# A change to a kernel

A Trainium2 kernel in raw Bass. Each change is traced through the code before it is run; then its result is given, and at the end why.

## The inputs

From the reference program:

~~~python
D_MODEL = 1024
BATCH = 1
SEQ = 256
DEPTH = 2
DEC_BATCH = 8
DEC_SEQ = 8
PAST_LEN = 2048
PAGE_SIZE = 128
POOL_GROUPS = 4
POOL_GROUP_DIM = 128
POOL_WIDTH = POOL_GROUPS * POOL_GROUP_DIM
POOL_WINDOWS = (2, 4, 8, 16)
POOL_BUF = max(POOL_WINDOWS) - 1
POOL_OUT_GROUP = D_MODEL // POOL_GROUPS
CONV_WIDTH = 512
CONV_KERNEL = 31
CONV_BUF = CONV_KERNEL - 1
DN_HEADS = 4
DN_DK = 128
DN_DV = 128
DN_QK = DN_HEADS * DN_DK
DN_V = DN_HEADS * DN_DV
QKV_WIDTH = 2 * DN_QK + DN_V
SHORT_KERNEL = 4
SHORT_BUF = SHORT_KERNEL - 1
CHUNK = 64
N_BRANCH = 3
POOL_OFF = 0
CONV_A_OFF = POOL_OFF + POOL_WIDTH
CONV_B_OFF = CONV_A_OFF + CONV_WIDTH
QKV_OFF = CONV_B_OFF + CONV_WIDTH
Z_OFF = QKV_OFF + QKV_WIDTH
DNA_OFF = Z_OFF + DN_V
DNB_OFF = DNA_OFF + DN_HEADS
GATE_OFF = DNB_OFF + DN_HEADS
IN_COLS = GATE_OFF + N_BRANCH * D_MODEL
D_FF = 2816
N_EXPERTS = 8
TOP_K = 2
D_FF_EXPERT = 1408
N_DENSE = (DEPTH + 1) // 2
N_MOE = DEPTH // 2
DEEPNORM_ALPHA = (2 * DEPTH) ** 0.25
~~~

The reference program's inputs, by name, type and shape:

~~~text
x_prompt: float32 [1, 256, 1024]
x_sample: float32 [8, 8, 1024]
state_pool: float32 [2, 8, 15, 512]
state_conv: float32 [2, 8, 30, 512]
state_qkv_conv: float32 [2, 8, 3, 1536]
state_delta: float32 [2, 8, 4, 128, 128]
w_in: float32 [2, 1024, 6664]
w_pool: float32 [2, 4, 128, 256]
pool_scale: float32 [2, 1024]
w_dw: float32 [2, 31, 512]
b_dw: float32 [2, 512]
conv_ln_g: float32 [2, 512]
conv_ln_b: float32 [2, 512]
w_conv_out: float32 [2, 512, 1024]
w_short: float32 [2, 4, 1536]
a_log: float32 [2, 4]
dt_bias: float32 [2, 4]
dn_norm_g: float32 [2, 128]
w_dn_out: float32 [2, 512, 1024]
w_out: float32 [2, 1024, 1024]
ln1_g: float32 [2, 1024]
ln1_b: float32 [2, 1024]
ffn_wg: float32 [1, 1024, 2816]
ffn_wu: float32 [1, 1024, 2816]
ffn_wd: float32 [1, 2816, 1024]
w_router: float32 [1, 1024, 8]
b_router: float32 [1, 8]
moe_wg: float32 [1, 8, 1024, 1408]
moe_wu: float32 [1, 8, 1024, 1408]
moe_wd: float32 [1, 8, 1408, 1024]
ln2_g: float32 [2, 1024]
ln2_b: float32 [2, 1024]
~~~

## The kernel

This version passes the check below. Parts that the changes do not touch are left out, as marked.

~~~python
import numpy as np
DEPTH, D, SEQ, NSEQ, TS = 2, 1024, 256, 8, 8
T = SEQ + NSEQ * TS
KT = D // 128
H = 4
CK, SK_, PB = 31, 4, 15
CB, SB = CK - 1, SK_ - 1
FT = 11
NE = 8
CAP = 128
ALPHA = (2 * DEPTH) ** 0.25
CHUNK = 64
# ... lines 13 to 30 left out
MG, MU, MD = 8, 8, FT
# ... lines 32 to 35 left out
PAR = {}
# ... lines 37 to 42 left out
CON = {}
# ... lines 44 to 51 left out
def build(nc, io):
# ... lines 53 to 56 left out
    ALU, ACT, AX = mybir.AluOpType, mybir.ActivationFunctionType, mybir.AxisListType
    ctx = ExitStack()
    with ctx:
        base = (nc.sbuf_base + 31) // 32 * 32
        def size(shape):
            return (int(np.prod(shape[1:])) * 4 + 31) // 32 * 32
        def lay(at, *plan):
            out = []
            for name, shape, dt in plan:
                assert base + at + size(shape) <= nc.sbuf_usable_end, (name, base + at + size(shape))
                out.append(nc.alloc_sbuf_tensor_at(name, shape, dt, offset=base + at))
                at += size(shape)
            return out + [at]
# ... lines 70 to 91 left out
        (qxp, qxs, qh, qT, kT, vT, Z, S, oT, tp, ts, TEMP) = lay(
            max(E1, E2), ("qxp", [128, 2, SB + SEQ], f32), ("qxs", [128, 2, NSEQ, SB + TS], f32),
            ("qh", [128, 12, NSEQ, SB], f32),
            ("qT", [128, H, T], f32), ("kT", [128, H, T], f32), ("vT", [128, H, T], f32), ("Z", [128, H, T], f32),
            ("S", [128, H, 128], f32), ("oT", [128, H, T], f32),
            ("tp", [128, 12, SB], f32), ("ts", [128, 12, NSEQ, SB], f32))
# ... lines 98 to 103 left out
        (vblk, _) = lay(E3 - size([1, 2, T]) - 4 * size([1, H, 128]), ("vblk", [64, NSEQ, 128], f32))
        (pw, _) = lay(max(E1, E2), ("pw", [128, 2, PB + SEQ], f32))
# ... lines 106 to 111 left out
        (gexp, _) = lay(HT, ("gexp", [128, NE, 128], f32))
# ... lines 113 to 115 left out
        (yh0, yl0, yh1, rk, rc, _) = lay(ACC + size([128, KT, T]), ("yh0", [128, D], f32r), ("yl0", [128, D], f32r),
                                         ("yh1", [128, D], f32r), ("rk", [128, 5, 3, NE], f32), ("rc", [128, 2, 3, NE, NE], f32))
        (yl1, _) = lay(SQAT, ("yl1", [128, D], f32r))
        assert size([1, D]) <= size([1, KT, NE]) + size([1, NE]) + size([1, 2, T]) + size([1, T])
        yh, yl = (yh0, yh1), (yl0, yl1)
        (sqx, _) = lay(sum(size(s) for s in ([1, NCON], [1, DEPTH, NPAR], [1, KT, T])), ("sqx", [128, KT, T], f32))
        XS = sum(size(s) for s in ([1, NCON], [1, DEPTH, NPAR], [1, KT, T]))
        (xeh, xel, xth, xtl, hTh, hTl, PT, Pm, E7) = lay(
            XS, ("xeh", [128, 2, KT, 2 * CAP], f32r), ("xel", [128, KT, 2 * CAP], f32r),
            ("xth", [128, 3, D], f32r), ("xtl", [128, 3, D], f32r),
            ("hTh", [128, FT, CAP], f32r), ("hTl", [128, FT, CAP], f32r),
# ... lines 127 to 132 stand in the diff
            return ctx.enter_context(nc.semaphore(name))
        def C(name, rows=128):
            o, w = CON[name]
            return con[0:rows, o:o + w]
        def ones(rows=128, n=128):
            return C("ones", rows).broadcast_to([rows, n])
        def picked(i):
            o, _ = CON["pick"]
# ... lines 141 to 143 left out
        def P(l, name, i=0):
            o, _ = PAR[name]
# ... lines 146 to 175 left out
        f_hhi, f_hlo, acc_init = sem("f_hhi"), sem("f_hlo"), sem("acc_init")
# ... lines 177 to 180 left out
        pos_done, flag_made, gate_made = sem("pos_done"), sem("flag_made"), sem("gate_made")
        xt_mm, xt_act, xt_dve = sem("xt_mm"), sem("xt_act"), sem("xt_dve")
        m_raw = [sem(f"m_raw{i}") for i in range(MRAW)]
# ... lines 184 to 189 stand in the diff
        m_yhi, m_ylo, m_sc, m_acc = sem("m_yhi"), sem("m_ylo"), sem("m_sc"), sem("m_acc")
        acc_ready = sem("acc_ready")
        block = ctx.enter_context(nc.Block())
        def rows(t):
            return 128 if t < 2 else 64
# ... lines 195 to 199 left out
        FIRST = [sum(len(groups_of(v)) for v in range(u)) for u in range(NU)]
# ... lines 201 to 203 left out
        def bank_free(eng, l, g):
            n = l * len(GROUPS) + g - 4
            if n >= 0:
                eng.wait_ge(*evicted(*divmod(n, len(GROUPS))))
# ... lines 208 to 260 left out
        def mwidth(i):
            return FUNIT if i < MG + MU else D
        def m_rest(n):
# ... lines 264 to 270 stand in the diff
        STEPS = []
        def whole(u):
# ... lines 273 to 329 left out
        def _(sp):
# ... lines 331 to 337 left out
            def load_experts(l):
                lo, hi = e_range(l)
                with sp.Fori(lo, hi) as e:
                    for i in range(FU):
                        sp.wait_ge(f_lo, e * FU + (i + 1))
                        k = KT if i < 2 * FT else FT
                        if l == 0:
                            o = i * UNIT if i < 2 * FT else 2 * FT * UNIT + (i - 2 * FT) * FUNIT
                            src = io["w_ffn"][bass.ds(e, 1), :, o:o + k * 128].rearrange("e p n -> p (e n)")
                            dst = fraw[:, i % 5, 0:k * 128]
                        else:
# ... lines 349 to 353 left out
                            src = w[:, o:o + k * n].rearrange("p (k n) -> p k n", n=n)[:, :, 128 * c:128 * c + 128]
                            dst = fraw[:, i % 5, 0:k * 128].rearrange("p (k n) -> p k n", n=128)
                        sp.dma_start(dst, src).then_inc(fraw_in[i % 5], 16)
            sp.dma_start(X[:, 0:4, :], io["x"][:, 0:4, :]).then_inc(xa_in, 16)
            for l in range(DEPTH):
                load_block(l, 0)
                if l == 0:
                    sp.dma_start(X[:, 4:8, :], io["x"][:, 4:8, :]).then_inc(xb_in, 16)
# ... lines 362 to 366 left out
                if l == 0:
                    for dst, src in ((con[:, :], io["con"]), (wrt[:, :, :], io["w_router"]), (brt[:, :], io["b_router"])):
                        sp.dma_start(dst, src).then_inc(con_in, 16)
                for dst, src in ((wab[:, :, :], io["w_ab"][l]), (cxs[:, :, :, :], io["st_conv"][l]),
                                 (pxs[:, :, :, :], io["st_pool"][l])):
                    sp.dma_start(dst, src).then_inc(state_in, 16)
                for b in range(2, NB):
                    load_block(l, b)
                    if b == (U_G + 20) // 2:
# ... lines 376 to 378 left out
                        for dst, src in ((io["o_conv_p"][l], cxp[:, :, SEQ:]), (io["o_conv_s"][l], cxs[:, :, :, :]),
                                         (io["o_pool_p"][l], pxp[:, :, SEQ:]), (io["o_pool_s"][l], pxs[:, :, :, :]),
                                         (io["o_qkv_p"][l], tp[:, :, :]), (io["o_qkv_s"][l], ts[:, :, :, :])):
                            sp.dma_start(dst, src).then_inc(out_done, 16)
# ... lines 383 to 408 left out
            for m in range(0, KT, 2):
                sp.wait_ge(aff_done, shifts(DEPTH, 1) - KT + m + 2)
                sp.dma_start(io["y"][:, m:m + 2, :], X[:, m:m + 2, :]).then_inc(out_done, 16)
            sp.wait_ge(out_done, (NOUT * DEPTH + KT // 2) * 16)
        @block.gpsimd
        def _(pool):
            def expert_rests(l):
                with pool.Fori(*e_range(l)) as e:
                    for i in range(FU):
                        w = UNIT if i < 2 * FT else FUNIT
                        pool.wait_ge(f_hi, e * FU + (i + 1))
                        pool.tensor_tensor(fl[:, i % 3, 0:w], fraw[:, i % 5, 0:w],
                                           fh[:, i % 3, 0:w].bitcast(f32), ALU.subtract).then_inc(f_lo, 1)
# ... lines 422 to 429 left out
            def tap(l, i, k):
                if k == 0:
                    return
                n = tap_at(l, i, k)
                pool.wait_ge(tap_made, n)
# ... lines 435 to 441 stand in the diff
                    r = rows(t)
                    pool.tensor_tensor(xs[0:r, t, :], xtl[0:r, t, :].bitcast(f32), xth[0:r, t, :].bitcast(f32),
                                       ALU.add).then_inc(tok_sum, 1)
                pool.dma_start(x_tok[0:1, :], xg[64:65, 2, :]).then_inc(tok_out, 16)
                for t in range(3):
                    pool.wait_ge(tok_sum, t + 1)
# ... lines 448 to 461 stand in the diff
                    pool.wait_ge(split_lo, x_split(l))
                for z in (cxp[:, :, 0:CB], pxp[:, :, 0:PB], qxp[:, :, 0:SB], ab[:, :, :]):
                    pool.memset(z, 0.0).then_inc(hist_zero, 1)
                for kind, x in STEPS:
                    if kind == "ptap":
                        tap(l, *x)
                    elif kind == "unit" and x > U_WO:
# ... lines 469 to 472 left out
                        pool.tensor_tensor(rstd[:, :], X[:, 0, :] if m == 1 else rstd[:, :], X[:, m, :], ALU.add)\
                            .then_inc(xsum, 1)
                if l == 0:
                    expert_rests(l)
# ... lines 477 to 484 stand in the diff
                        sums(f_dev, 8 + 8 * (1 + NE), fsum, 0)
                pool.sem_inc(acc_summed, 1)
        @block.scalar
        def _(act):
            steps = [0]
            def link(ins):
                steps[0] += 1
                ins.then_inc(ach, 1)
                act.wait_ge(ach, steps[0])
            def head(n):
# ... lines 495 to 501 left out
                act.activation(Wh[:, n % 3, :], raw[:, b % 3, u % 2, :], ACT.Copy).then_inc(w_hi, 1)
            def unit(l, u):
# ... lines 504 to 506 left out
                bank = gbank(l, FIRST[u])
                pr, sa = bank[:, 0:SEQ], bank[:, SEQ:T].rearrange("p (b t) -> p b t", b=NSEQ)
                if u < U_AB:
# ... lines 510 to 520 left out
                    act.activation(ts[:, u, :, :], sa[:, :, TS - SB:TS], ACT.Copy).then_inc(tails_done, 1)
                    act.activation(qxp[:, u % 2, SB:], pr, ACT.Copy)
                    act.activation(qxs[:, u % 2, :, SB:], sa, ACT.Copy).then_inc(evict_act, 1)
                elif u < U_POOL:
                    i = (u - U_AB) // 2
                    if (u - U_AB) % 2 == 0:
                        act.activation(cxp[:, i, CB:], pr, ACT.Copy, scale=0.5)
                        act.activation(cxs[:, i, :, CB:], sa, ACT.Copy, scale=0.5).then_inc(evict_act, 1)
                    else:
                        if i:
                            act.wait_ge(glu_done, l * 4 + i)
                        act.activation(std[:, :], bank[:, 0:T], ACT.Tanh, scale=0.5).then_inc(evict_act, 1)
                elif u < U_Z:
                    act.activation(pxp[:, u - U_POOL, PB:], pr, ACT.Copy)
                    act.activation(pxs[:, u - U_POOL, :, PB:], sa, ACT.Copy).then_inc(evict_act, 1)
                elif u < U_G:
# ... lines 537 to 540 left out
                    act.activation(sq[:, i % 2, :], bank[:, 0:T], ACT.Tanh, scale=0.5).then_inc(evict_act, 1)
                else:
                    act.activation(G[:, u - U_G, :], bank[:, 0:T], ACT.Tanh, scale=0.5).then_inc(evict_act, 1)
# ... lines 544 to 557 left out
            def tap(l, i, k):
# ... lines 559 to 564 left out
                dst = cacc[:, i, :] if k == 0 else G[:, 20 + n % 4, :]
# ... lines 566 to 576 left out
            def qact(l, i):
                dst = (qT, kT, vT)[i // 4][:, i % 4, :]
# ... lines 579 to 581 left out
                act.activation(yb[:, i % 2, :], dst, ACT.Tanh, scale=0.5).then_inc(qt_done, 1)
                if i < 8:
# ... lines 584 to 586 left out
                    act.activation(sq[:, i % 2, :], dst, ACT.Square).then_inc(sqr_done, 1)
# ... lines 588 to 590 left out
            def ab_part(l, stage):
                if stage == 0:
                    act.wait_ge(ab_made, l + 1)
                    act.activation(std[0:8, :], PS[6][0:8, 0:T], ACT.Copy).then_inc(ab_moved, 1)
# ... lines 595 to 605 left out
            def ln(l, w):
                k, n0 = 8, ln_at(l, w)
                src = (None, X, acc)[w]
# ... lines 609 to 612 left out
                for m in range(k):
                    act.wait_ge(ln_cent, n0 + m + 1)
                    act.activation(sqx[:, m, :], src[:, m, :], ACT.Square).then_inc(ln_sq, 1)
# ... lines 616 to 618 left out
                if (l, w) == (DEPTH - 1, 2):
                    for m in range(k):
                        act.wait_ge(ln_norm, n0 + m + 1)
                        act.activation(X[:, m, :], X[:, m, :], ACT.Identity, bias=P(l, "ln2_b", m)).then_inc(aff_done, 1)
# ... lines 623 to 649 left out
            def dsplit(l):
                act.wait_ge(unit_done, l * NU + U_YP)
                for i in range(4):
                    act.wait_ge(d_made, l * 8 + 2 * i + 2)
                    act.activation(Xh[:, 4 + i, :], dif[:, i, :], ACT.Copy).then_inc(split_hi, 1)
            def csplit(l):
                for m in range(4):
                    act.wait_ge(csilu, l * 4 + m + 1)
                    act.activation(Xh[:, m, :], cacc[:, m, :], ACT.Copy, scale=0.5).then_inc(split_hi, 1)
            def delta(l, t, name):
# ... lines 660 to 687 left out
                elif name == "NT":
                    act.activation(NT[0:r, :, 0:r], b4[0:r], ACT.Copy).then_inc(inc, 1)
                elif name == "u":
                    if t < 2:
                        act.activation(uu[:, :, :], b4, ACT.Copy).then_inc(inc, 1)
                    else:
                        act.activation(uu[:, :, 0:r], b4, ACT.Copy).then_inc(inc, 1)
                elif name == "w":
                    act.activation(wT[:, :, 0:r], b4, ACT.Copy).then_inc(inc, 1)
                elif name == "v":
                    act.activation(vn[0:r, :, :], b[0:r, :].rearrange("p (h n) -> p h n", h=H), ACT.Copy).then_inc(inc, 1)
# ... lines 699 to 710 left out
            def rms(l, h):
                act.wait_ge(o_made, l * 4 + h + 1)
                act.activation(Xh[:, 4 + h, :], oT[:, h, :], ACT.Copy).then_inc(split_hi, 1)
            def mix(l, m):
                act.wait_ge(mix_done, l * 8 + m + 1)
                act.activation(Mh[:, m, :], G[:, m, :], ACT.Copy).then_inc(split_hi, 1)
            def fhead(e, i):
# ... lines 718 to 720 left out
                act.activation(fh[:, i % 3, 0:w], fraw[:, i % 5, 0:w], ACT.Copy).then_inc(f_hi, 1)
            def ffn(l):
                lo, hi = e_range(l)
                def hhead(e, j):
# ... lines 725 to 728 left out
                    act.activation(Hh[:, j, :], hf[:, j % 2, :], ACT.Copy).then_inc(f_hhi, 1)
# ... lines 730 to 750 left out
            def router(l):
                act.wait_ge(rt_made, 1)
                act.activation(std[0:8, :], PS[6][0:8, 0:T], ACT.Copy).then_inc(rt_moved, 1)
            def gates_everywhere():
                for t in range(3):
                    for half in range(2):
                        act.wait_ge(gb_done, 2 * t + half + 1)
                        act.activation(gbc[:, 4 * half:4 * half + 4, cols(t)],
                                       PS[6 + half][:, :].rearrange("p (e n) -> p e n", e=4)[:, :, 0:rows(t)], ACT.Copy)\
                            .then_inc(gb_copied, 1)
            def mhead(n):
                w = mwidth(n % MN)
                act.wait_ge(*m_loaded(n))
                if n >= MS:
# ... lines 765 to 788 stand in the diff
                        act.wait_ge(m_sc, 8 * (e // 2))
                    for c in range(2):
                        act.activation(yh[e % 2][:, 512 * c:512 * c + 512], PS[6 + c][:, :], ACT.Copy, scale=gslot[:, e:e + 1])\
                            .then_inc(m_yhi, 1)
                for n in range(MT):
                    e, i = divmod(n, MN)
# ... lines 795 to 798 left out
                    if (i == 4 and e == 0) or (i == 7 and e % 2 == 0 and e < NE - 2):
                        p = 0 if i == 4 else e // 2 + 1
                        act.wait_ge(m_gs, p + 1)
                        act.activation(gslot[:, 2 * p:2 * p + 2], PS[3][:, 0:4:2], ACT.Copy).then_inc(m_gsc, 1)
                    if i == MG - 1:
                        act.wait_ge(m_done, e * MN + MG)
# ... lines 805 to 807 left out
                    if i == 4 and e % 2:
                        act.wait_ge(m_pt, e // 2 + 1)
                        for j in range(2):
                            act.activation(PT[:, j, :], PS[3 + j][:, 0:T], ACT.Copy).then_inc(m_ptc, 1)
                    if i == MG + MU - 1:
                        for c in range(3):
                            k = min(4, FT - 4 * c)
                            act.wait_ge(m_t, e * 3 + (c + 1))
# ... lines 816 to 824 stand in the diff
                    act.wait_ge(xa_in if m < 4 else xb_in, 16)
                act.activation(Xh[:, m, :], X[:, m, :], ACT.Copy).then_inc(split_hi, 1)
                if m % 4 == 3:
                    head(m // 4)
            for l in range(DEPTH):
# ... lines 830 to 858 left out
                else:
                    router(l)
                    experts()
                    with act.If(overflow(act)):
                        act.wait_ge(m_acc, 4 * NE)
                        for m in range(KT):
                            act.activation(Xh[:, m, :], X[:, m, :], ACT.Copy).then_inc(split_hi, 1)
# ... lines 866 to 869 left out
        def _(pe):
# ... lines 871 to 937 left out
            def ln(l, w):
# ... lines 939 to 945 left out
                pe.matmul(PS[6][:, 0:T], ones(), rstd[:, :], start=True, stop=True).then_inc(ln_sum, 1)
# ... lines 947 to 950 left out
            def delta(l, t, name):
# ... lines 952 to 993 left out
                elif name in ("kt", "vt"):
# ... lines 995 to 997 left out
                    src = kT if name == "kt" else vT
# ... lines 999 to 1073 left out
                else:
                    h, half = int(name[1]), int(name[2])
                    if half == 0:
                        pe.wait_ge(vblk_made, l * 4 + h + 1)
                    ins = pe.matmul(b[:, :], kd[0:64, h, :], vblk[:, 4 * half:4 * half + 4, :], start=True, stop=True)
                ins.then_inc(dmm, 1)
# ... lines 1080 to 1086 stand in the diff
                    if q == 1:
                        router_tokens()
# ... lines 1089 to 1091 left out
            def gates_everywhere():
                for t in range(3):
                    pe.wait_ge(gx_made, t + 2)
                    for e in range(NE):
                        if e % 4 == 0 and t:
                            pe.wait_ge(gb_copied, 2 * t + e // 4 - 1)
                        ins = pe.matmul(PS[6 + e // 4][:, 128 * (e % 4):128 * (e % 4) + rows(t)], gexp[0:rows(t), e, :],
                                        C("ident", rows(t))[:, 0:rows(t)], start=True, stop=True)
                        if e % 4 == 3:
                            ins.then_inc(gb_done, 1)
            def experts():
# ... lines 1103 to 1126 stand in the diff
                        pe.wait_ge(m_tlo, 3 * e)
                    pe.wait_ge(m_p, 2 * p + 2)
                    if p < 2:
# ... lines 1130 to 1135 stand in the diff
                            ins = pe.matmul(PS[3][:, 2 * j:2 * j + 2], Pm[0:rows(t), p % 2, t, j, :].bitcast(f32),
                                            gate[0:rows(t), t, i:NE + 1:NE - i], start=(t == 0), stop=(t == 2))
# ... lines 1138 to 1145 left out
                def scatter(pair, m):
                    if m == 0:
                        pe.wait_ge(m_ylo, 4 * pair + 4)
                        pe.wait_ge(m_ptc, 2 * pair + 2)
                    elif m > 1:
                        pe.wait_ge(m_acc, 8 * pair + m - 1)
# ... lines 1152 to 1167 left out
                def last_up(e, rows_, xs):
                    for k in rows_:
                        pe.wait_ge(*m_rest(e * MN + MG + k))
                    for c in range(3):
# ... lines 1172 to 1174 left out
                        for k in rows_:
                            n, (xh, xl) = e * MN + MG + k, xs(k)
                            pe.matmul(o, xl, mh[:, n % MS, s], start=False, stop=False)
                            pe.matmul(o, xh, ml[:, n % MS, s], start=False, stop=False)
                            ins = pe.matmul(o, xh, mh[:, n % MS, s], start=False, stop=(k == MU - 1))
                            if c == 2:
# ... lines 1181 to 1202 stand in the diff
                            if k == MG and e % 2:
# ... lines 1204 to 1210 stand in the diff
                        if k == 2 and e == 0:
                            slots(0, 0)
# ... lines 1213 to 1215 left out
                            scatter(e // 2 - 1, k - SCAT)
                    for k in range(SCAT, MU - 2):
# ... lines 1218 to 1234 stand in the diff
                        if k % 4 == 0:
                            pe.wait_ge(m_tlo, e * 3 + (k // 4 + 1))
                        wide(e * MN + MG + MU + k, PS[6:8], D, hTh[:, k, :], hTl[:, k, :], k == 0, k == MD - 1)
# ... lines 1238 to 1289 left out
        def _(dve):
# ... lines 1291 to 1295 left out
            def link(ins):
                dve.wait_ge(vch, step(ins))
            def seqs(ap):
                return ap.rearrange("p (b t) -> p b t", b=NSEQ)
            def qconv(l, i):
                dst = (qT, kT, vT)[i // 4][:, i % 4, :]
# ... lines 1302 to 1304 left out
                for k in range(SK_):
                    w = P(l, "w_short", SK_ * i + k)
                    for part in (0, 1):
                        src = qxp[:, s, k:k + SEQ] if part == 0 else qxs[:, s, :, k:k + TS]
# ... lines 1309 to 1319 left out
            def qact(l, i):
                dst = (qT, kT, vT)[i // 4][:, i % 4, :]
# ... lines 1322 to 1350 left out
            def pool(l, i, part):
# ... lines 1352 to 1354 left out
                src = pxp[:, i, :] if part == 0 else pxs[:, i, :, :]
# ... lines 1356 to 1376 left out
            def tap(l, i, k):
                w = P(l, "w_dw", CK * i + k)
                for part in (0, 1):
                    src = cxp[:, i, k:k + SEQ] if part == 0 else cxs[:, i, :, k:k + TS]
# ... lines 1381 to 1392 left out
            def ln(l, w):
                k, n0 = 8, ln_at(l, w)
                src = (None, X, acc)[w]
# ... lines 1396 to 1437 left out
            def acc_start(l):
                dve.wait_ge(aff_done, shifts(l, 2))
                dve.tensor_scalar(acc[:, :, :], X[:, :, :], ALPHA, None, ALU.mult).then_inc(acc_init, 1)
# ... lines 1441 to 1464 left out
            def delta(l, t, name):
# ... lines 1466 to 1478 left out
                if name[0] == "n":
                    i = int(name[1])
                    dst = (qT if i < 4 else kT)[:, i % 4, :]
# ... lines 1482 to 1525 left out
                elif name == "A":
                    link(dve.tensor_tensor(decT[0:r, :, 0:r], decT[0:r, :, 0:r], over(C("cum_" + p, r), H), ALU.mult))
                    dve.wait_ge(*read(l, 0, "n3"))
                    dst = eg[:, :, :] if t < 2 else wT[:, :, 64:128]
# ... lines 1530 to 1534 left out
                    link(dve.tensor_tensor(XX[0:r, :, 0:r], XX[0:r, :, 0:r], over(C("ident", r)[:, 0:r], H), ALU.add))
                    dve.wait_ge(*read(l, t, "NT"))
                    link(dve.tensor_tensor(YY[0:r, :, 0:r], NT[0:r, :, 0:r], lev(0, "lev0t"), ALU.mult))
                    dve.tensor_tensor(YY[0:r, :, 0:r], YY[0:r, :, 0:r], over(C("ident", r)[:, 0:r], H), ALU.add)\
# ... lines 1539 to 1549 left out
                elif name in ("p0", "p1"):
                    q = slice(64 * int(name[1]), 64 * int(name[1]) + 64)
                    dve.wait_ge(*read(l, t, "u"))
                    dve.tensor_tensor(vn[q, :, :], uu[q, :, :], b4[q], ALU.subtract).then_inc(inc, 1)
# ... lines 1554 to 1560 left out
                elif name == "p":
# ... lines 1562 to 1565 left out
                    dve.tensor_tensor(at[0], at[0], both[:, :, :, 0, :], ALU.subtract).then_inc(inc, 1)
# ... lines 1567 to 1571 left out
                elif name[0] == "s":
                    h, half = int(name[1]), int(name[2])
# ... lines 1574 to 1589 left out
            def wrest(n):
# ... lines 1591 to 1595 left out
                dve.tensor_tensor(Wl[:, n % 3, :], raw[:, b % 3, u % 2, :],
                                  Wh[:, n % 3, :].bitcast(f32), ALU.subtract).then_inc(w_lo, 1)
# ... lines 1598 to 1621 left out
            def mix(l, m):
                dve.wait_ge(split_hi, split(l, "m", m))
                dve.tensor_tensor(Ml[:, m, :], G[:, m, :], Mh[:, m, :].bitcast(f32), ALU.subtract).then_inc(split_lo, 1)
# ... lines 1625 to 1636 left out
            def ffn(l):
                lo, hi = e_range(l)
                def rest(e, j):
                    dve.wait_ge(f_hhi, e * FT + (j + 1))
                    dve.tensor_tensor(Hl[:, j, :], hf[:, j % 2, :], Hh[:, j, :].bitcast(f32), ALU.subtract).then_inc(f_hlo, 1)
                dve.wait_ge(acc_init, 1 if l == 0 else 3)
# ... lines 1643 to 1660 left out
                        dve.tensor_tensor(acc[:, m, :], acc[:, m, :], PS[(2 * FT + m) % 6][:, 0:T], ALU.add).then_inc(f_dev, 1)
                dve.wait_ge(f_dev, 8 + 8 * hi)
# ... lines 1663 to 1668 stand in the diff
                for t in range(3):
                    ins = dve.tensor_tensor(lg[0:rows(t), t, :], PS[7][0:rows(t), 8 * t:8 * t + 8], brt[0:rows(t), :], ALU.add)
                link(ins)
# ... lines 1672 to 1681 left out
                dve.tensor_tensor(ex, lg, mx.broadcast_to([128, 3, NE]), ALU.subtract).then_inc(rt_top, 1)
# ... lines 1683 to 1692 left out
            def gates_everywhere():
                for t in range(3):
                    if t:
                        dve.wait_ge(gb_done, 2 * t)
                    dve.tensor_copy(gexp[:, :, :], along(gate[:, t, 0:NE], 128)).then_inc(gx_made, 1)
            def mlo(n):
                w = mwidth(n % MN)
                dve.wait_ge(m_hi, n + 1)
# ... lines 1701 to 1725 stand in the diff
                    dve.tensor_copy(row[:, 2 * p:2 * p + 2], PS[3][:, 1:4:2]).then_inc(m_row, 1)
                def y_rest(e):
                    for c in range(2):
                        dve.wait_ge(m_yhi, 2 * e + c + 1)
                        s = slice(512 * c, 512 * c + 512)
                        dve.scalar_tensor_tensor(out=yl[e % 2][:, s], in0=PS[6 + c][:, :], scalar=gslot[:, e:e + 1],
                                                 in1=yh[e % 2][:, s].bitcast(f32), op0=ALU.mult, op1=ALU.subtract).then_inc(m_ylo, 1)
# ... lines 1733 to 1753 stand in the diff
                        y_rest(e - 1)
                    if n + 3 < MT and i != MG + MU - 1:
                        mlo(n + 3)
                    if SCAT <= i < SCAT + 8 and e and e % 2 == 0:
                        add(e // 2 - 1, i - SCAT)
                    if i in (3, 4) and e % 2 == 0 and e < NE - 2:
# ... lines 1760 to 1765 stand in the diff
                        dve.wait_ge(m_silu, e * 3 + 3)
                        for c in range(3):
                            if c < 2:
                                dve.wait_ge(m_up, 2 * e + c + 1)
                            else:
                                dve.wait_ge(m_done, e * MN + MG + MU)
# ... lines 1772 to 1774 left out
                        for c in range(3):
                            if c == 1:
                                mlo(n + 3)
                            k = min(4, FT - 4 * c)
                            dve.wait_ge(m_thi, e * 3 + (c + 1))
# ... lines 1780 to 1788 stand in the diff
                dve.wait_ge(m_acc, 4 * NE)
            for m in range(KT):
                dve.wait_ge(split_hi, m + 1)
                dve.tensor_tensor(Xl[:, m, :], X[:, m, :], Xh[:, m, :].bitcast(f32), ALU.subtract).then_inc(split_lo, 1)
# ... lines 1793 to 1854 left out
def _constants():
    i, j = np.arange(128)[:, None], np.arange(128)[None, :]
    out = np.zeros((128, NCON), np.float32)
    def put(name, a):
        o, w = CON[name]
        out[:a.shape[0], o:o + w] = a.reshape(a.shape[0], w)
    put("ident", (i == j).astype(np.float32))
    put("ones", np.ones((128, 1), np.float32))
    put("pick", np.tile((np.arange(15) == 7).astype(np.float32), (128, 1)))
    for p, n, c in (("p", 128, CHUNK), ("s", 64, TS)):
# ... lines 1865 to 1868 left out
        put("strict_" + p, (same & (a > b)).astype(np.float32))
        put("ind_" + p, (a // c == np.arange(8)[None]).astype(np.float32))
    lev = [((i >> (s + 1)) == (j >> (s + 1))) & ((i >> s) & 1 == 1) & ((j >> s) & 1 == 0) for s in range(6)]
    put("lev", np.stack(lev, 1).astype(np.float32))
    put("lev0t", lev[0].T.astype(np.float32))
# ... lines 1874 to 1880 stand in the diff
    return np.moveaxis(a.reshape(a.shape[:-1] + (-1, 128)), -1, 0)
def kernel(**inputs):
# ... lines 1883 to 1941 left out
    io = {k: nc.dram_tensor(k, v.shape, mybir.dt.from_np(v.dtype), kind="ExternalInput").ap() for k, v in arrays.items()}
    io |= {k: nc.dram_tensor(k, s, mybir.dt.float32, kind="ExternalOutput").ap() for k, s in outs.items()}
# ... lines 1944 to 1955 left out
~~~

## The check

Each version is built for the chip and then run in the instruction-level simulator with its race detector on. The run must end, and the outputs must be finite and agree with the reference within bounds. A version can fail by a data race, a semaphore race, a deadlock, NaN or inf, wrong values, a read of memory that it has not written, or a refusal by the build. The simulator fills memory that was never written with NaN and refuses most reads of bytes that still belong to an earlier tile.

## Change 1, to the kernel above

~~~diff
--- before.py
+++ after.py
@@ -127,6 +127,7 @@
             ("PT", [CAP, 2, T], f32r), ("Pm", [128, 2, 3, 2, CAP], f32r))
         assert E7 <= XS + 2 * size([1, KT, T]) + 12 * UNIT * 4
         (xg, xs, _) = lay(XS + size([1, 2, KT, 2 * CAP]) + size([1, KT, 2 * CAP]), ("xg", [128, 3, D], f32), ("xs", [128, 3, D], f32))
+        (xf, _) = lay(E7 - size([1, FT, CAP]) - size([1, 2, T]) - size([1, 2, 3, 2, CAP]), ("xf", [128, D], f32))
         x_tok = nc.dram_tensor("x_tok", (T + 1, D), f32).ap()
         PS = [ctx.enter_context(nc.psum_tensor(f"ps{i}", [128, 512], f32)) for i in range(8)]
         def sem(name):
@@ -184,6 +185,7 @@
         m_hi, m_lo, m_done, m_up = sem("m_hi"), sem("m_lo"), sem("m_done"), sem("m_up")
         m_p, m_pt, m_ptc, m_gs, m_gsc, m_row = sem("m_p"), sem("m_pt"), sem("m_ptc"), sem("m_gs"), sem("m_gsc"), sem("m_row")
         tok_zero, tok_sum, tok_out = sem("tok_zero"), sem("tok_sum"), sem("tok_out")
+        x0_mm, x0_moved = sem("x0_mm"), sem("x0_moved")
         xg_in = [sem(f"xg_in{j}") for j in range(2)]
         m_g, m_xea, m_xev = sem("m_g"), sem("m_xea"), sem("m_xev")
         m_silu, m_h, m_t, m_thi, m_tlo = sem("m_silu"), sem("m_h"), sem("m_t"), sem("m_thi"), sem("m_tlo")
@@ -264,7 +266,6 @@
             return m_lo, n + 1
         def m_loaded(n):
             return m_raw[n % MRAW], (n // MRAW + 1) * 16
-        XA0, XV0 = 6, 2
         def overflow(eng):
             eng.wait_ge(flag_made, 1)
             return eng.value_load(flag[0:1, 0:1], min_val=0, max_val=1) > 0
@@ -435,7 +436,7 @@
                 pool.wait_ge(tap_added, n - 1)
                 pool.tensor_tensor(cacc[:, i, :], cacc[:, i, :], G[:, 20 + n % 4, :], ALU.add).then_inc(tap_added, 1)
             def token_rows():
-                pool.wait_ge(m_g, 8)
+                pool.wait_ge(x0_mm, 2)
                 pool.memset(xg[64:65, 2, :], 0.0).then_inc(tok_zero, 1)
                 pool.wait_ge(tok_zero, 1)
                 for t in range(3):
@@ -448,14 +449,12 @@
                     pool.dma_start(x_tok[1 + 128 * t:1 + 128 * t + rows(t), :], xs[0:rows(t), t, :])\
                         .then_inc(tok_out, 16)
                 pool.wait_ge(tok_out, 64)
-            def fetch(pair):
-                pool.wait_ge(m_row, pair)
-                if pair > 1:
-                    pool.wait_ge(m_g, 8 + 2 * (2 * pair - 2))
-                for j in range(2):
-                    pool.indirect_dma_start(xg[:, j, :], None, x_tok[:, :],
-                                            bass.IndirectOffsetOnAxis(ap=row[:, 2 * pair + j:2 * pair + j + 1], axis=0))\
-                        .then_inc(xg_in[j], 16)
+            def fetch(e):
+                pool.wait_ge(m_row, e // 2 + 1)
+                if e > 2:
+                    pool.wait_ge(m_g, 2 * e - 2)
+                pool.indirect_dma_start(xg[:, e % 2, :], None, x_tok[:, :],
+                                        bass.IndirectOffsetOnAxis(ap=row[:, e:e + 1], axis=0)).then_inc(xg_in[e % 2], 16)
             pool.sem_inc(f_lo, 5)
             for l in range(DEPTH):
                 if l:
@@ -477,8 +476,8 @@
                     sums(f_dev, 8 + 8, asum, 0)
                 else:
                     token_rows()
-                    for pair in range(1, NE // 2):
-                        fetch(pair)
+                    for e in range(1, NE):
+                        fetch(e)
                     sums(m_acc, 4 * NE - 8, asum, KT - 1)
                     with pool.If(overflow(pool)):
                         expert_rests(l)
@@ -765,24 +764,24 @@
                     act.wait_ge(m_done, n - MS + 1)
                 act.activation(mh[:, n % MS, 0:w], mraw[:, n % MRAW, 0:w], ACT.Copy).then_inc(m_hi, 1)
             def experts():
+                def turned(e, n):
+                    act.wait_ge(m_g, 2 * e + n + 1)
+                    act.activation(xeh[:, 0, 4 * n:4 * n + 4, CAP * (e % 2):CAP * (e % 2) + CAP],
+                                   PS[n if e else 3 + n][:, :].rearrange("p (k n) -> p k n", k=4), ACT.Copy).then_inc(m_xea, 1)
                 for q in range(6):
-                    t, half = divmod(q, 2)
+                    half, t = divmod(q, 3)
                     act.wait_ge(xt_mm, q + 1)
                     act.activation(xth[0:rows(t), t, 512 * half:512 * half + 512], PS[q][0:rows(t), :], ACT.Copy)\
                         .then_inc(xt_act, 1)
                 mhead(2)
                 act.wait_ge(rt_top, 1)
                 act.activation(rk[:, 2], rk[:, 2], ACT.Exp).then_inc(rt_exp, 1)
+                for half in range(2):
+                    act.wait_ge(x0_mm, half + 1)
+                    act.activation(xf[:, 512 * half:512 * half + 512], PS[0 if half else 6][:, :], ACT.Copy).then_inc(x0_moved, 1)
+                turned(0, 0)
+                turned(0, 1)
                 mhead(3)
-                for n in range(6):
-                    act.wait_ge(m_g, n + 1)
-                    dst = xeh[:, 0, 2 * n:2 * n + 2, :] if n < 4 else xel[:, 2 * n - 8:2 * n - 6, :]
-                    act.activation(dst, PS[(7, 6, 0, 1, 2, 3)[n]][:, :].rearrange("p (k n) -> p k n", k=2), ACT.Copy)\
-                        .then_inc(m_xea, 1)
-                def turned(e, n):
-                    act.wait_ge(m_g, 8 + 2 * e + n + 1)
-                    act.activation(xeh[:, 0, 4 * n:4 * n + 4, CAP * (e % 2):CAP * (e % 2) + CAP],
-                                   PS[n][:, :].rearrange("p (k n) -> p k n", k=4), ACT.Copy).then_inc(m_xea, 1)
                 def y_head(e):
                     act.wait_ge(m_done, (e + 1) * MN)
                     if e >= 2:
@@ -816,9 +815,9 @@
                             act.activation(hTh[:, 4 * c:4 * c + k, :],
                                            PS[3 + c][:, 0:128 * k].rearrange("p (k n) -> p k n", k=k), ACT.Copy)\
                                 .then_inc(m_thi, 1)
-                        if e < NE - 2:
-                            turned(e, 0)
-                            turned(e, 1)
+                        if e < NE - 1:
+                            turned(e + 1, 0)
+                            turned(e + 1, 1)
                 y_head(NE - 1)
             for m in range(KT):
                 if m % 4 == 0:
@@ -1080,7 +1079,7 @@
             def router(l):
                 eight(wrt, PS[6], shifts(l, 2) - KT, rt_made)
                 for q in range(6):
-                    t, half = divmod(q, 2)
+                    half, t = divmod(q, 3)
                     for k in range(4):
                         ins = pe.transpose(PS[q][0:rows(t), 128 * k:128 * k + 128], X[:, 4 * half + k, cols(t)], C("ident"))
                     ins.then_inc(xt_mm, 1)
@@ -1103,24 +1102,27 @@
                 pe.wait_ge(gx_made, 1)
                 for t in range(3):
                     for s in range(t + 1):
-                        pe.matmul(PS[7][0:rows(t), 8 * t:8 * t + 8],
-                                  C("upto", rows(s))[:, 0:rows(t)] if s == t else ones(rows(s), rows(t)),
-                                  rk[0:rows(s), 3, s, :], start=(s == 0), stop=(s == t))
+                        ins = pe.matmul(PS[7][0:rows(t), 8 * t:8 * t + 8],
+                                        C("upto", rows(s))[:, 0:rows(t)] if s == t else ones(rows(s), rows(t)),
+                                        rk[0:rows(s), 3, s, :], start=(s == 0), stop=(s == t))
+                ins.then_inc(pos_done, 1)
                 for s in range(3):
                     ins = pe.matmul(PS[7][:, 32:40], ones(rows(s)), rk[0:rows(s), 3, s, :], start=(s == 0), stop=(s == 2))
                 ins.then_inc(pos_done, 1)
-                def gather(bank, src, pair, n):
-                    for k in range(2):
-                        f = 256 * n + 128 * k
-                        for t in range(3):
-                            ins = pe.matmul(bank[:, 256 * k:256 * k + 256], src[0:rows(t), t, f:f + 128],
-                                            Pm[0:rows(t), pair % 2, t, :, :].rearrange("p a n -> p (a n)"),
-                                            start=(t == 0), stop=(t == 2))
-                    ins.then_inc(m_g, 1)
-                def turn_next(e, n):
+                def gather_first(half):
+                    pe.wait_ge(m_p, 1)
+                    pe.wait_ge(xt_act, 3 * half + 3)
+                    pe.wait_ge(xt_dve, 3 * half + 3)
+                    for t in range(3):
+                        o, r, f = PS[0 if half else 6][:, :], rows(t), slice(512 * half, 512 * half + 512)
+                        pe.matmul(o, Pm[0:r, 0, t, 0, :], xtl[0:r, t, f], start=(t == 0), stop=False)
+                        ins = pe.matmul(o, Pm[0:r, 0, t, 0, :], xth[0:r, t, f], start=False, stop=(t == 2))
+                    ins.then_inc(x0_mm, 1)
+                def turn(e, n):
                     for k in range(4):
                         f = 512 * n + 128 * k
-                        ins = pe.transpose(PS[n][:, 128 * k:128 * k + 128], xg[:, e % 2, f:f + 128], C("ident"))
+                        ins = pe.transpose(PS[n if e else 3 + n][:, 128 * k:128 * k + 128],
+                                           xg[:, e % 2, f:f + 128] if e else xf[:, f:f + 128], C("ident"))
                     ins.then_inc(m_g, 1)
                 def slots(e, p):
                     if e:
@@ -1130,6 +1132,7 @@
                         pe.wait_ge(gate_made, 1)
                     if p == 1:
                         pe.wait_ge(m_gsc, 1)
+                        pe.wait_ge(m_row, 1)
                     for j in range(2):
                         i = 2 * p + j
                         for t in range(3):
@@ -1181,22 +1184,24 @@
                                 ins.then_inc(m_done, 1)
                         if c < 2:
                             ins.then_inc(m_up, 1)
-                pe.wait_ge(m_p, 2)
-                pe.wait_ge(xt_act, 6)
-                for n in range(8):
-                    if n >= 2:
-                        pe.wait_ge(xt_dve, n - 1 if n < 4 else 6)
-                    gather(PS[(7, 6, 0, 1, 2, 3, 4, 5)[n]], xth if n < 4 else xtl, 0, n % 4)
+                for half in range(2):
+                    gather_first(half)
+                for half in range(2):
+                    pe.wait_ge(x0_moved, half + 1)
+                    turn(0, half)
                 for e in range(NE):
                     h = slice(CAP * (e % 2), CAP * (e % 2) + CAP)
-                    if e <= NE - 2:
-                        pe.wait_ge(m_xea, XA0 + 2 * e)
-                        pe.wait_ge(m_xev, XV0 + 2 * e)
+                    if e:
+                        pe.wait_ge(m_xea, 2 * e + 2)
+                        pe.wait_ge(m_xev, 2 * e + 2)
                     if e:
                         pe.wait_ge(m_silu, e * 3)
                     def fed(k):
                         return xeh[:, 0, k, h], xel[:, k, h]
                     for k in range(8 + SCAT):
+                        if not e and k in (0, 4):
+                            pe.wait_ge(m_xea, k // 4 + 1)
+                            pe.wait_ge(m_xev, k // 4 + 1)
                         if k < MG:
                             wide(e * MN + k, PS[0:3], FUNIT, *fed(k), k == 0, k == MG - 1)
                         else:
@@ -1204,7 +1209,7 @@
                                 pe.wait_ge(m_ptc, 2 * (e // 2) + 2)
                             elif k == MG and e < NE - 2:
                                 pe.wait_ge(m_gsc, e // 2 + 2)
-                                pe.wait_ge(m_row, e // 2 + 1)
+                                pe.wait_ge(m_row, e // 2 + 2)
                             wide(e * MN + k, PS[3:6], FUNIT, *fed(k - MG), k == MG, False)
                         if k == 2 and e % 2:
                             places_turned(e)
@@ -1218,17 +1223,17 @@
                         wide(e * MN + MG + k, PS[3:6], FUNIT, *fed(k), False, False)
                     last_up(e, (MU - 2, MU - 1), fed)
                     for c in range(3):
-                        if c == 2 and e < NE - 2:
+                        if c == 2 and e < NE - 1:
                             pe.wait_ge(m_silu, e * 3 + 3)
-                            pe.wait_ge(xg_in[e % 2], 16 * (e // 2 + 1))
-                            turn_next(e, 0)
+                            pe.wait_ge(xg_in[(e + 1) % 2], 16 * (e // 2 + 1))
+                            turn(e + 1, 0)
                         pe.wait_ge(m_h, e * 3 + (c + 1))
                         for k in range(4 * c, min(4 * c + 4, FT)):
                             ins = pe.transpose(PS[3 + c][:, 128 * (k % 4):128 * (k % 4) + 128], sg1[:, 128 * k:128 * k + 128],
                                                C("ident"))
                         ins.then_inc(m_t, 1)
-                    if e < NE - 2:
-                        turn_next(e, 1)
+                    if e < NE - 1:
+                        turn(e + 1, 1)
                     pe.wait_ge(m_ylo, 2 * e)
                     pe.wait_ge(m_acc, 8 * (e // 2))
                     for k in range(MD):
@@ -1663,6 +1668,8 @@
             def router(l):
                 lg, mx, ex, cnt = rk[:, 0], rk[:, 1, :, 0:1], rk[:, 2], rk[:, 3]
                 link(dve.memset(rk[:, :, :, :], 0.0))
+                dve.memset(posm[:, :, :], 0.0)
+                dve.tensor_copy(gate[:, :, NE], C("tok"))
                 mlo(0)
                 mlo(1)
                 dve.wait_ge(rt_done, 1)
@@ -1701,25 +1708,21 @@
                 dve.tensor_tensor(ml[:, n % MS, 0:w], mraw[:, n % MRAW, 0:w],
                                   mh[:, n % MS, 0:w].bitcast(f32), ALU.subtract).then_inc(m_lo, 1)
             def experts(l):
-                mlo(2)
-                dve.wait_ge(pos_done, 1)
-                dve.tensor_copy(gate[:, :, NE], C("tok"))
-                link(dve.memset(posm[:, :, :], -1.0))
-                for t in range(3):
-                    r = rows(t)
-                    link(dve.tensor_tensor(posm[0:r, t, 0:NE], PS[7][0:r, 8 * t:8 * t + 8], rk[0:r, 3, t, :], ALU.mult))
-                    link(dve.tensor_scalar(posm[0:r, t, 0:NE], posm[0:r, t, 0:NE], 1.0, None, ALU.subtract))
-                link(dve.tensor_reduce(rk[:, 1, 0, 0:1], PS[7][:, 32:40], AX.X, ALU.max))
-                dve.tensor_scalar(flag[:, :], rk[:, 1, 0, 0:1], CAP + 0.5, None, ALU.is_gt).then_inc(flag_made, 1)
+                def x_rest(half):
+                    for t in range(3):
+                        q, s = 3 * half + t, slice(512 * half, 512 * half + 512)
+                        dve.wait_ge(xt_act, q + 1)
+                        dve.tensor_tensor(xtl[0:rows(t), t, s], PS[q][0:rows(t), :], xth[0:rows(t), t, s].bitcast(f32),
+                                          ALU.subtract).then_inc(xt_dve, 1)
                 def places(e):
                     for t in range(3):
                         ins = dve.tensor_scalar(Pm[:, e // 2 % 2, t, e % 2, :], C("slot"), posm[:, t, e:e + 1], None,
                                                 ALU.is_equal)
                     ins.then_inc(m_p, 1)
                 def turned(e, n):
-                    dve.wait_ge(m_xea, XA0 + 2 * e + n + 1)
+                    dve.wait_ge(m_xea, 2 * e + n + 1)
                     own = slice(CAP * (e % 2), CAP * (e % 2) + CAP)
-                    dve.tensor_tensor(xel[:, 4 * n:4 * n + 4, own], PS[n][:, :].rearrange("p (k n) -> p k n", k=4),
+                    dve.tensor_tensor(xel[:, 4 * n:4 * n + 4, own], PS[n if e else 3 + n][:, :].rearrange("p (k n) -> p k n", k=4),
                                       xeh[:, 0, 4 * n:4 * n + 4, own].bitcast(f32), ALU.subtract).then_inc(m_xev, 1)
                 def slot_rows(p):
                     dve.wait_ge(m_gsc, p + 1)
@@ -1733,21 +1736,20 @@
                 def add(pair, m):
                     dve.wait_ge(m_sc, 8 * pair + m + 1)
                     dve.tensor_tensor(acc[:, m, :], acc[:, m, :], PS[6 + m % 2][:, 0:T], ALU.add).then_inc(m_acc, 1)
+                x_rest(0)
+                dve.wait_ge(pos_done, 1)
+                dve.tensor_tensor(posm[:, 0:2, 0:NE], PS[7][:, 0:16].rearrange("p (t e) -> p t e", t=2), rk[:, 3, 0:2, :], ALU.mult)
+                link(dve.tensor_tensor(posm[0:64, 2, 0:NE], PS[7][0:64, 16:24], rk[0:64, 3, 2, :], ALU.mult))
                 places(0)
+                x_rest(1)
+                dve.wait_ge(pos_done, 2)
+                link(dve.tensor_reduce(rk[:, 1, 0, 0:1], PS[7][:, 32:40], AX.X, ALU.max))
+                dve.tensor_scalar(flag[:, :], rk[:, 1, 0, 0:1], CAP + 0.5, None, ALU.is_gt).then_inc(flag_made, 1)
+                mlo(2)
+                turned(0, 0)
+                turned(0, 1)
                 places(1)
-                for q in range(6):
-                    t, half = divmod(q, 2)
-                    s = slice(512 * half, 512 * half + 512)
-                    dve.wait_ge(xt_act, q + 1)
-                    dve.tensor_tensor(xtl[0:rows(t), t, s], PS[q][0:rows(t), :], xth[0:rows(t), t, s].bitcast(f32),
-                                      ALU.subtract).then_inc(xt_dve, 1)
                 gate_weights()
-                for n in (6, 7):
-                    dve.wait_ge(m_g, n + 1)
-                    dve.tensor_copy(xel[:, 2 * n - 8:2 * n - 6, :], PS[n - 2][:, :].rearrange("p (k n) -> p k n", k=2))\
-                        .then_inc(m_xev, 1)
-                acc_start(l)
-                dve.wait_ge(acc_init, 2)
                 for n in range(MT):
                     e, i = divmod(n, MN)
                     if i == 0 and e:
@@ -1760,6 +1762,11 @@
                         if e:
                             dve.wait_ge(m_pt, e // 2)
                         places(e + 2 + i - 3)
+                    if n == 4:
+                        slot_rows(0)
+                    if n == 5:
+                        acc_start(l)
+                        dve.wait_ge(acc_init, 2)
                     if i == 7 and e % 2 == 0 and e < NE - 2:
                         slot_rows(e // 2 + 1)
                     if i == MG + MU - 1:
@@ -1780,9 +1787,9 @@
                             dve.tensor_tensor(hTl[:, 4 * c:4 * c + k, :],
                                               PS[3 + c][:, 0:128 * k].rearrange("p (k n) -> p k n", k=k),
                                               hTh[:, 4 * c:4 * c + k, :].bitcast(f32), ALU.subtract).then_inc(m_tlo, 1)
-                        if e < NE - 2:
-                            turned(e, 0)
-                            turned(e, 1)
+                        if e < NE - 1:
+                            turned(e + 1, 0)
+                            turned(e + 1, 1)
                 y_rest(NE - 1)
                 for m in range(8):
                     add(NE // 2 - 1, m)
@@ -1874,7 +1881,7 @@
     put("invcnt", np.tile(np.concatenate([1.0 / np.minimum(np.arange(16) + 1, w) for w in WINDOWS]).astype(np.float32), (128, 1)))
     put("upto", (i <= j).astype(np.float32))
     put("tok", i + 128 * np.arange(3)[None, :] + 1)
-    put("slot", np.tile(np.arange(128, dtype=np.float32), (128, 1)))
+    put("slot", np.tile(np.arange(1, 129, dtype=np.float32), (128, 1)))
     put("before", np.tile((np.arange(NE)[None, :] < np.arange(NE)[:, None]).astype(np.float32).ravel(), (128, 1)))
     return out
 def _tiles(a):
~~~

### Trace

1. Hunks in order.
 - `xf` [128, D] is laid at E7 minus three sizes. `x0_mm` and `x0_moved` are added, and XA0/XV0 go.
 - Pool: `token_rows` waits `x0_mm` 2. `fetch` works per expert on `xg[:, e % 2]`, `xg_in`, `m_row`, `m_g`.
 - ACT: quarter order becomes (half, t). It adds `xf` copies from PS[6]/PS[0], and `turned(0, n)` from PS[3+n]. `turned(e + 1, n)` runs for e < 7.
 - PE: the same quarter order, `pos_done` incremented twice, `gather_first`, `turn`, new waits on `m_row`, `m_xea`, `m_xev`.
 - DVE: `posm` zeroed and the `gate` token column written in `router`; position, flag, split and `acc_start` are reordered; `slot_rows(0)` is added.
 - Constants: `slot` becomes 1..128.

2. Space and aliasing of `xf`. The tail of that lay is hTh, hTl, PT, Pm, E7, so subtracting hTl, PT and Pm gives the start of hTl. `xf` takes 4096 bytes and hTl takes 11·128·4 = 5632. hTl is first written after expert 0's `m_thi`, which follows `turn(0, 1)` on PE. Both `xf` halves are written by ACT before `x0_moved` 1 and 2, and `turn(0, half)` waits `x0_moved, half + 1`. No unwritten byte is read.

3. Are the first banks free? Quarters q = 3·half + t occupy PS[0..5]. `gather_first(0)` writes PS[6], whose router logits ACT copied before the quarters it waits for (`xt_act` 3). `gather_first(1)` writes PS[0] after `xt_act` 6 and `xt_dve` 6. `turn(0, n)` writes PS[3] and PS[4] after the same waits. Expert 0 then writes PS[0] at k = 0, after `x0_moved` 2. `slots(0, 0)` at k = 2 reuses PS[3], with `m_xev` 1 already waited at k = 0. At k = 4, `m_xea` 2 and `m_xev` 2 cover tiles 4..7.

4. Gather values. Every first matmul has `start=(t == 0)` on the xtl term and the last has `stop=(t == 2)` on the xth term, six per half. Pm[:, 0, t, 0] needs only `places(0)`, which raises `m_p` to 1. Rows are 128, 128, 64. The one-hot sum of high and low returns the token row in fp32. Operands are f32r on both sides, output 512 fp32, one bank.

5. Slot numbering. `upto` is i <= j, so the cumulative count is 1 for the first chosen token. Multiplying by the mask gives 0 for others, and `slot` 1..128 matches ranks 1..128. Rows 64..127 of t = 2 keep the memset zero and match nothing. The former subtraction of 1 and the base of -1 are replaced consistently.
 The memset of `posm` carries no link, but later links in `router` follow it on the in-order Vector queue. Where `posm` and `gate` are laid is left out, so an older tenant cannot be excluded or shown.

6. Token rows on Pool. `xs` overlays xtl and `xg` overlays xth. `x0_mm` 2 means that both gathers have read them, and through PE's waits both splits have finished. Row 64 of `xg[.., 2]` lies outside the 64 used rows. `fetch(1)` comes after `tok_out` 64, so the sums and stores are done before xth[:, 1] is overwritten.

7. Fetch counts. e = 1 waits `m_row` 1; e = 2 and 3 wait 2; e = 7 waits 4. DVE supplies `slot_rows(0)` at n = 4, then p = 1, 2, 3 at i = 7 of e = 0, 2, 4. For e = 3, `m_g` 4 is the end of turn(1), the prior reader of slot 1; e = 7 waits 12, the end of turn(5). PE waits for xg_in[1] ≥ 16 at e = 0, xg_in[0] ≥ 16 at e = 1, xg_in[1] ≥ 32 at e = 2 and ≥ 64 at e = 6. Fetches 1, 3, 5, 7 supply the last exactly. A later fetch in one slot is issued only after the turn that consumed the earlier, so no early increment fills a count.

8. Middle and last expert. At e = 3, turn(4, ·) raises `m_g` to 9 and 10. ACT waits 2·4 + n + 1, DVE waits the same values of `m_xea`, and PE waits 10 at the top of e = 4. At e = 6 the totals reach 16, and e = 7 waits 16; e = 7 itself turns nothing. PS[0] is reused after `m_silu, e * 3 + 3`. The target half of xeh/xel last fed expert e-1, whose matmuls precede the turn on PE.

9. Could the starting order hang? DVE x_rest(0) needs only ACT's first three quarters. `pos_done` 1 needs `gx_made`, from the router. `m_p` 1, then x_rest(1), then `xt_dve` 6 release PE. ACT reaches its `xf` copies after mhead(2) and the exponential, whose `rt_top` came from the router. `mlo(2)` waits `m_hi` 3, from mhead(2). slot_rows(0) at n = 4 needs slots(0, 0), which PE issues at k = 2 after `m_p` 2 from places(1) and `gate_made` from gate_weights, both before the DVE loop. PE's `m_row` 2 at k = 8 needs slot_rows(1) at n = 7; its producer is slots(0, 1), whose exact place is left out but was needed before k = 8 for `m_gsc` 2 already. No cycle appears.

10. `acc_start` at n = 5 reads X and precedes the first `add` (e = 2). The overflow path waits on `m_acc` 32, after it. This closes.

11. The split `pos_done`. PE issues the six rank matmuls into PS[7][:, 0:24], with `ins.then_inc(pos_done, 1)`. Immediately after, without a wait, three more go to `PS[7][:, 32:40]`, and only then comes the second increment. DVE runs `dve.wait_ge(pos_done, 1)` and then `dve.tensor_tensor(posm[:, 0:2, 0:NE], PS[7][:, 0:16]...`, followed by a read of PS[7][0:64, 16:24].
 Is there an edge between those reads and the last three matmuls? PE waits for nothing from DVE between the increments; its next wait is `m_p` 1, after all three. DVE waits for 2 only after places(0) and x_rest(1). So a PE write and a Vector read of bank 7, same quadrants, stand unordered. Columns are disjoint, but the Trainium skill's PSUM page says that TensorE writing and VectorE reading one bank × quadrant together raises PSUM_COLLISION even on disjoint columns, and that the guard has to be per bank. The old code had one increment after all matmuls, which ordered both.

12. Does timing hide it? x_rest(0), three 512-wide Vector subtractions, sits between `gx_made` and the read. That likely delays the read past nine narrow matmuls, yet no semaphore enforces it. A detector that judges by order sees the pair; one that judges overlap in time may not. The neighbouring code takes care at this level: slot_rows waits `m_gsc` before reading PS[3] columns 1:4:2, though ACT reads only 0:4:2.

13. Weighing. Counts, values, aliasing and progress close on the printed lines, apart from the unseen place of `posm`. The open place is bank 7 between the two `pos_done` increments, met early in the experts of layer 1. The forecast is a reported conflict on that bank, with real doubt because the overlap is only possible and not certain in time.

Verdict before the run: it fails with a data race (chance of passing: 44 in 100).

### Result

The version failed with a data race.

~~~text
PsumBankConflict: PSUM bank conflict (core 0): DVE READ(ps7) and the earlier PE WRITE(ps7) both use PSUM bank 7, partitions 0-31, and nothing orders them: the earlier instruction is PE instruction #5768 and engine DVE is only synchronized with PE instructions through #5766.
Prior Instruction I-11820 :  PE Matmult out=[dt.float32@ps7_set+32:[[512, 128], [1, 8]]] in=[dt.float32@rk_125_set+80:[[120, 128], [1, 8]], dt.float32@con_49_set+128:[[2019, 128], [0, 128]]] start_tensor_calc=False stop_tensor_calc=False tile_size=(128, 128) tile_position=(0, 0) 
Current Instruction I-17869 : DVE TensorTensor wait:S[pos_done]>=1 out=[dt.float32@posm_68_set:[[27, 128], [9, 2], [1, 8]]] in=[dt.float32@ps7_set:[[512, 128], [1, 16]], dt.float32@rk_125_set+72:[[120, 128], [1, 16]]] op=AluOpType.mult 
~~~

## Trying a fix

Step 11 found it: ps7 is bank 7, PE #5766 carries `pos_done` 1, and #5768, writing column 32, is a middle count matmul behind it. The first Vector read must follow all nine matmuls; one increment after the last supplies that, without another bank or a handshake.

~~~diff
--- before.py
+++ after.py
@@ -1103,8 +1103,7 @@
                 for t in range(3):
                     for s in range(t + 1):
-                        ins = pe.matmul(PS[7][0:rows(t), 8 * t:8 * t + 8],
-                                        C("upto", rows(s))[:, 0:rows(t)] if s == t else ones(rows(s), rows(t)),
-                                        rk[0:rows(s), 3, s, :], start=(s == 0), stop=(s == t))
-                ins.then_inc(pos_done, 1)
+                        pe.matmul(PS[7][0:rows(t), 8 * t:8 * t + 8],
+                                  C("upto", rows(s))[:, 0:rows(t)] if s == t else ones(rows(s), rows(t)),
+                                  rk[0:rows(s), 3, s, :], start=(s == 0), stop=(s == t))
                 for s in range(3):
                     ins = pe.matmul(PS[7][:, 32:40], ones(rows(s)), rk[0:rows(s), 3, s, :], start=(s == 0), stop=(s == 2))
@@ -1743,5 +1742,4 @@
                 places(0)
                 x_rest(1)
-                dve.wait_ge(pos_done, 2)
                 link(dve.tensor_reduce(rk[:, 1, 0, 0:1], PS[7][:, 32:40], AX.X, ALU.max))
                 dve.tensor_scalar(flag[:, :], rk[:, 1, 0, 0:1], CAP + 0.5, None, ALU.is_gt).then_inc(flag_made, 1)
~~~

The only `pos_done` increment now sits on the ninth matmul, so the wait for 1 puts every PE write of bank 7 before the rank reads and the later maximum. The wait for 2 is gone, so no count is missing, and PE reaches the increment without needing this read. What remains is what the early stop may have hidden: the place of `posm` and `gate` in `router`, the reuse of `xf`, and the per-expert fetch counts, which trace cleanly where printed. Chance of passing: 80 in 100.

The patched version passed the check.

The run confirms that one increment behind all nine matmuls cures the conflict; the patched version was not run on a chip. The forecast's "every PE write of bank 7" is too wide: `wide` writes `PS[6:8]` later, and only the nine are meant. The patch gives up the early release of the rank read. Keeping both increments and both waits, and moving `pe.wait_ge(m_p, 1)` ahead of the count matmuls, would likely keep it, untested.

## Why change 1 failed

The Trainium skill's PSUM page gives the rule: accesses by two engines have to be ordered by bank and quadrant, not by column. Before the change, one increment after the whole run of matmuls ordered the rank reads and the maximum.

On a chip (not run), that page says such an overlap raises PSUM_COLLISION and mostly gives wrong reads. `x_rest(0)` probably delays the read enough to miss it, but nothing enforces that.

The trace in hindsight. Step 11 decided it, and it holds. Step 12's doubt, whether a detector needs overlap in time, is settled: the message objects because "nothing orders them". Steps 5 and 9 leaned on left-out lines, for the place of `posm` and for where `slots(0, 1)` is issued. Step 9 also took the first `gx_made` increment from unprinted router code. The patched version keeps those parts and passes, so in the simulator they were harmless.

To carry over. When one semaphore increment after a run of matmuls is split so that a reader can start earlier, check whether the matmuls behind the first increment still write the bank and quadrants being read, even in other columns, with nothing to order them after the read.
